# A change to a kernel

A Trainium2 kernel in raw Bass. Each change is traced through the code before it is run; then its result is given, and at the end why.

## The inputs

From the reference program:

~~~python
D_MODEL = 1024
BATCH = 1
SEQ = 512
DEPTH = 2
GRID_W = 64
CTX_LEN = 256
N_MIXERS = 4
MIX_DIFF, MIX_GMLP, MIX_NATTEN, MIX_FOURIER = 0, 1, 2, 3
CTX_READERS = (MIX_DIFF, MIX_NATTEN)
EPS = 1e-6
NEG_INF = -1e30
ROPE_BASE = 10000.0
DA_HEADS = 8
DA_HEAD_DIM = 64
DA_V_DIM = 2 * DA_HEAD_DIM
DA_WIDTH = DA_HEADS * DA_V_DIM
DA_Q_BLOCK = 128
GM_CHUNK = 128
GM_GROUPS = 8
GM_WIDTH = 2 * D_MODEL
GM_GROUP_DIM = GM_WIDTH // GM_GROUPS
NA_HEADS = 16
NA_HEAD_DIM = D_MODEL // NA_HEADS
NA_WIDTH = NA_HEADS * NA_HEAD_DIM
NA_WIN_R = 8
NA_WIN_C = 16
NA_COL_BLOCK = 16
NA_COL_BAND = 2 * NA_COL_BLOCK
FN_GROUPS = 4
N_EXPERTS = 16
EXPERT_DIM = D_MODEL
EC_CAPACITY_FACTOR = 2
kernel_name = 'hybrid_diffusion_trunk'
_drawn_inputs = setup_inputs
def setup_inputs(seed: int = 0) -> dict:
    key = jax.random.key(seed)
    keys = iter(jax.random.split(key, 40))
    def nrm(shape, scale):
        return jax.random.normal(next(keys), shape, jnp.float32) * scale
    def gain(shape):
        return 1.0 + nrm(shape, 0.02)
    n_a, n_b, n_c, n_d = [len(range(kind, DEPTH, N_MIXERS)) for kind in range(N_MIXERS)]
    d = D_MODEL
    return {
        'x': nrm((BATCH, SEQ, d), 1.0),
        'c': nrm((BATCH, d), 1.0),
        'ctx': nrm((BATCH, CTX_LEN, d), 1.0),
        'c_ctx': nrm((d,), 1.0),
        'ada_w': nrm((DEPTH, d, 6 * d), 0.5 * d ** -0.5),
        'ada_b': nrm((DEPTH, 6 * d), 0.01),
        'mixer_norm_g': gain((DEPTH, d)),
        'moe_norm_g': gain((DEPTH, d)),
        'router_w': nrm((DEPTH, d, N_EXPERTS), d ** -0.5),
        'moe_w_gate': nrm((DEPTH, N_EXPERTS, d, EXPERT_DIM), d ** -0.5),
        'moe_w_up': nrm((DEPTH, N_EXPERTS, d, EXPERT_DIM), d ** -0.5),
        'moe_w_down': nrm((DEPTH, N_EXPERTS, EXPERT_DIM, d), EXPERT_DIM ** -0.5),
        'da_w_in': nrm((n_a, d, 3 * DA_WIDTH), d ** -0.5),
        'da_lambda_q1': nrm((n_a, DA_HEAD_DIM), 0.1),
        'da_lambda_k1': nrm((n_a, DA_HEAD_DIM), 0.1),
        'da_lambda_q2': nrm((n_a, DA_HEAD_DIM), 0.1),
        'da_lambda_k2': nrm((n_a, DA_HEAD_DIM), 0.1),
        'da_subln_g': gain((n_a, DA_V_DIM)),
        'da_w_out': nrm((n_a, DA_WIDTH, d), DA_WIDTH ** -0.5),
        'gm_w_in': nrm((n_b, d, 2 * GM_WIDTH), d ** -0.5),
        'gm_v_g': gain((n_b, GM_WIDTH)),
        'gm_w_s': nrm((n_b, GM_GROUPS, GM_CHUNK, GM_CHUNK), GM_CHUNK ** -0.5),
        'gm_b_s': 1.0 + nrm((n_b, GM_GROUPS, GM_CHUNK), 0.02),
        'gm_w_out': nrm((n_b, GM_WIDTH, d), GM_WIDTH ** -0.5),
        'na_w_in': nrm((n_c, d, 3 * NA_WIDTH), d ** -0.5),
        'na_rpb': nrm((n_c, NA_HEADS, 2 * NA_WIN_R - 1, 2 * NA_WIN_C - 1), 0.1),
        'na_w_out': nrm((n_c, NA_WIDTH, d), NA_WIDTH ** -0.5),
        'fn_w_out': nrm((n_d, d, d), d ** -0.5),
        'final_norm_g': gain((d,)),
    }
def setup_inputs(seed=0):
    import zlib
    import numpy as np
    out = dict(_drawn_inputs(seed))
    spreads = {}
    factors = {'ada_b': 3.028,
     'mixer_norm_g': 6.823,
     'moe_norm_g': 6.159,
     'da_lambda_q1': 6.556,
     'da_lambda_k1': 8.0,
     'da_lambda_q2': 6.363,
     'da_lambda_k2': 8.0,
     'da_subln_g': 8.0,
     'gm_v_g': 8.0,
     'gm_b_s': 8.0,
     'final_norm_g': 2.719}
    for name, (base, spread) in spreads.items():
        noise = np.random.default_rng([zlib.crc32(name.encode()), seed]).standard_normal(out[name].shape)
        drawn = base * np.exp(spread * noise) if base else spread * noise
        out[name] = jnp.asarray(drawn.astype(out[name].dtype))
    for name, factor in factors.items():
        out[name] = (out[name] * factor).astype(out[name].dtype)
    return out
~~~

## The kernel

This version passes the check below. Parts that the changes do not touch are left out, as marked.

~~~python
from contextlib import ExitStack
import numpy as np
import concourse.bass as bass
from concourse import mybir
F32 = mybir.dt.float32
F32R = mybir.dt.float32r
BF16 = mybir.dt.bfloat16
I32 = mybir.dt.int32
ALU = mybir.AluOpType
ACT = mybir.ActivationFunctionType
AX = mybir.AxisListType
P = 128
D = 1024
DT = D // P
# ... lines 15 to 44 left out
def shape_constants():
    cos, sin = rope_tables()
    ident = np.eye(P, dtype=np.float32)
    tri = np.triu(np.ones((P, P), np.float32))
# ... lines 49 to 51 left out
def build(nc, ctx, t, out):
    base = 16512
    def at(name, kb, shape, dt=F32):
        return nc.alloc_sbuf_tensor_at(name, shape, dt, offset=base + int(kb * KB))
# ... lines 56 to 62 left out
    def sem(name):
        return ctx.enter_context(nc.semaphore(name))
    XT = at("XT", 0, [P, DT, SEQ])
    ident = small("ident", [P, P])
    ones = small("ones", [P, P])
# ... lines 68 to 70 left out
    ones_b = small("ones_b", [P, P], BF16)
    CT1 = small("CT1", [P, R_N])
    CT2 = small("CT2", [P, 96])
    silu_c = small("silu_c", [P, DT, 32])
# ... lines 75 to 98 left out
    st4 = small("st4", [P, 2, TT])
    aff_c = small("aff_c", [P, 2])
    M8 = small("M8", [NE, 8])
    vsq = small("vsq", [P, TT, 4])
    XR = at("XR", 58, [P, TT, D])
    CR = at("CR", 74, [P, CT, D])
    CXT = at("CXT", 82, [P, DT, CTX])
    SQ0 = at("SQ0", 90, [P, DT, SEQ])
    SQC = at("SQC", 111, [P, DT, CTX])
    DGC = at("DGC", 119, [P, CT, P])
    ROWS1 = at("ROWS1", 106, [R_N, P])
    ROWS2 = at("ROWS2", 107, [96, P])
    TRI0 = at("TRI0", 108, [P, P])
    ROWX = at("ROWX", 202, [P, SEQ])
    ROWC = at("ROWC", 204, [P, CTX])
    U0 = at("U0", 58, [P, DT, SEQ])
    UC0 = at("UC0", 74, [P, DT, CTX])
# ... lines 116 to 122 stand in the diff
    st0l = [at(f"st0l_{i}", 174 + 8 * i, [P, 4, 256], F32R) for i in range(2)]
    QF = at("QF", 58, [P, HEADS, SEQ])
    KF = at("KF", 74, [P, HEADS, KEYS])
    VF = at("VF", 98, [P, KT, D])
    COS = at("COS", 198, [P, SEQ])
# ... lines 128 to 133 stand in the diff
    KB_ = [at(f"KB{i}", 132 + 16 * i, [P, 2, KEYS], F32R) for i in range(2)]
    AT = [at(f"AT{i}", 154 + 3 * i, [P, KT, P]) for i in range(2)]
    QD = at("QD", 42, [P, 2, SEQ])
    KD = at("KD", 201.5, [P, 2, KEYS])
    E = [at(f"E{i}", 162 + 6 * i, [P, 2, KEYS]) for i in range(4)]
    OSQ = [at(f"OSQ{i}", (160, 201)[i], [P, P]) for i in range(2)]
    VB = [at(f"VB{i}", (46, 198)[i], [P, KT, P]) for i in range(2)]
    OF = at("OF", 26, [P, HEADS, SEQ])
    DGA = [at("DGA0", 42, [P, TT, P]), at("DGA1", 44, [P, TT, P])]
    OHh = at("OHh", 122, [P, HEADS, SEQ], F32R)
    OHl = at("OHl", 138, [P, HEADS, SEQ], F32R)
    rawo = [at(f"rawo_{i}", (50, 54, 186, 190, 194, 50, 54, 186)[i], [P, 2, 512]) for i in range(8)]
    stoh = [at(f"stoh_{i}", 154 + 8 * i, [P, 2, 512], F32R) for i in range(2)]
    stol = [at(f"stol_{i}", 158 + 8 * i, [P, 2, 512], F32R) for i in range(2)]
    WR = 8
    ring = [at(f"ring_{i}", 26 + 16 * i, [P, 4, D]) for i in range(WR)]
    XTM = at("XTM", 154, [P, TT, D])
# ... lines 151 to 189 left out
    ROWF = at("ROWF", 74, [P, SEQ])
    bank = [ctx.enter_context(nc.psum_tensor(f"bank{i}", [P, 512], F32)) for i in range(2)]
    sc_a = ctx.enter_context(nc.psum_tensor("sc_a", [P, 1536], F32))
    sc_b = ctx.enter_context(nc.psum_tensor("sc_b", [P, 1536], F32))
    SCP = [sc_a, sc_b]
    PB = [bank[0][:, :], bank[1][:, :]] + [s[:, 512 * i:512 * i + 512] for s in SCP for i in range(3)]
    s_small = sem("small_loads_landed")
    s_xload = sem("x_landed")
    s_cload = sem("ctx_landed")
    s_unit = sem("streams_normed")
    s_const = sem("constants_ready")
    s_rowT = sem("rows_transposed")
    s_ct = sem("columns_copied")
    s_silu = sem("silu_c_ready")
    s_xtT = sem("stream_blocks_transposed")
    s_xtc = sem("stream_blocks_copied")
# ... lines 206 to 211 stand in the diff
    s_coef = sem("norm_coefficients_ready")
    s_dve = sem("vector_chain")
    s_act = sem("scalar_chain")
    class Norm:
        TOTAL = dict(squares=DT, parts=1, copied=1, sums=1, diag=1, spread=1, scaled=DT, hi=DT, lo=DT)
        sems = {k: sem(f"norm_{k}") for k in TOTAL}
        def __init__(self, before, applied_before):
            self.before, self.applied_before = before, applied_before
        def __getitem__(self, name):
            return self.sems[name]
        def __call__(self, name, n):
            summed = name in ("squares", "sums")
            return self.sems[name], n + self.TOTAL[name] * (self.before if summed else self.applied_before)
    nx, nc_, nm0, ng, nm1, nf = Norm(0, 0), Norm(1, 1), Norm(2, 2), Norm(3, 2), Norm(4, 3), Norm(5, 3)
    s_hi = sem("w_hi_ready")
    s_lo = sem("w_lo_ready")
# ... lines 228 to 235 left out
    s_gel = sem("v_activated")
# ... lines 237 to 248 left out
    HEAD_PIECES = 16
# ... lines 250 to 272 left out
    def pe_sums(pe, N, sq, rows):
        for d in range(DT):
            pe.wait_ge(*N("squares", d + 1))
            g = d % 4 * 32
            mm = nc.tensor.matmul(rows[g:g + 32, 0:sq.shape[2]], ones[:, 0:32], sq[:, d, :], start=(d < 4),
# ... lines 278 to 288 left out
    def pe_spread(pe, done, dg, acc, n):
        for i in range(n):
            mm = nc.tensor.matmul(acc[:, i * P:(i + 1) * P], ones[:, :], dg[:, i, :], start=True, stop=True)
        mm.then_inc(done, 1)
    def rsqrt(ch, sums, n, scale):
        v, y, a = nv[:, 0:n], ny[:, 0:n], na[:, 0:n]
        ch.link(nc.vector.tensor_scalar(v, sums, scale, EPS, ALU.mult, ALU.add))
        ch.link(nc.vector.tensor_scalar(y.bitcast(I32), v.bitcast(I32), 1, None, ALU.logical_shift_right))
        ch.link(nc.vector.tensor_scalar(y.bitcast(I32), y.bitcast(I32), -1.0, float(0x5F3759DF), ALU.mult, ALU.add))
        for _ in range(3):
            ch.link(nc.vector.tensor_tensor(a, y, y, ALU.mult))
            ch.link(nc.vector.scalar_tensor_tensor(a, a, -0.5, v, ALU.mult, ALU.mult))
            ch.link(nc.vector.scalar_tensor_tensor(y, a, 1.5, y, ALU.add, ALU.mult))
# ... lines 302 to 311 left out
    def sp_projections(sp):
        sp.dma_start(XR[:, :, :], t["x"][0].rearrange("(a p) n -> p a n", p=P)).then_inc(s_xload, 16)
        sp.dma_start(CR[:, :, :], t["ctx"][0].rearrange("(a p) n -> p a n", p=P)).then_inc(s_cload, 16)
        sp.wait_ge(s_cload, 16)
        for m in range(16):
            if m >= RA:
                sp.wait_ge(s_ada, m - RA + 1)
            c0 = m % 2 * 1024
            sp.dma_start(rawa[m % RA][:, :], t["ada_w"][0, m // 2 * P:m // 2 * P + P, c0:c0 + 1024]).then_inc(
                s_aland[m % RA], 16)
        with sp.Fori(0, 2) as body:
            for step in range(2):
                for kind, m, half in STEP:
                    if kind == "w":
                        k = step * 6 + m * 2 + half
                        sp.wait_ge(s_lo, body * 12 + (k + 1))
                        src = t["da_w_in"][0, half * 512:half * 512 + 512, :].rearrange("(a p) n -> p a n", p=P)
                        sp.dma_start(raww[k % RW_][:, :, :], src[:, :, bass.ds(body * 512 + (m * D + step * 256), 256)]
# ... lines 330 to 336 stand in the diff
                            s_aland[k % RA], 16)
    def pe_ada(pe, piece, m, landed, bank_=PB[7]):
        pe.wait_ge(*landed)
        for j in range(2):
            g = 2 * (m % 2) + j
            mm = nc.tensor.matmul(bank_[32 * g:32 * g + 32, :], silu_c[:, m // 2, :], piece[:, 512 * j:512 * j + 512],
                                  start=(m < 2), stop=(m >= 14))
        mm.then_inc(s_ada, 1)
    def pe_ada_columns(pe, n, bank_=PB[7]):
        pe.wait_ge(s_ads, n + 1)
        for b in range(4):
            mm = nc.tensor.transpose(bank_[:, b * P:(b + 1) * P], ADS[:, b * P:(b + 1) * P], ident[:, :])
        mm.then_inc(s_adt, 1)
    def pe_head(pe):
        pe.wait_ge(s_small, SMALL)
        pe.wait_ge(s_const, 3)
        nc.tensor.transpose(PB[0][:, 0:R_N], ROWS1[:, :], ident[0:R_N, 0:R_N]).then_inc(s_rowT, 1)
# ... lines 354 to 365 left out
            mm.then_inc(s_xtT, 1)
        pe_sums(pe, nx, SQ0, PB[5])
        pe_sums(pe, nc_, SQC, PB[6])
        pe.wait_ge(s_silu, 2)
        for n in range(16):
            pe_ada(pe, rawa[n % RA], n, (s_aland[n % RA], (n // RA + 1) * 16))
            if n == 0:
                pe_sums_by_token(pe, nx, ROWX, PB[4])
                pe_sums_by_token(pe, nc_, ROWC, PB[4][:, TT:])
            if n == 3:
                pe.wait_ge(*nx("diag", 1))
                pe_spread(pe, nx["spread"], DG0, PB[0], TT)
                pe.wait_ge(*nc_("diag", 1))
                pe_spread(pe, nc_["spread"], DGC, PB[3], CT)
        pe_ada_columns(pe, 0)
    def pe_projections(pe):
        with pe.Fori(0, 2) as body:
# ... lines 383 to 393 stand in the diff
                    for j in range(4):
                        kt, first, last = half * 4 + j, half == 0 and j == 0, half == 1 and j == 3
                        if m == 0:
                            pe.wait_ge(*nx("lo", kt + 1))
                            for h in range(2):
                                if first:
                                    pe.wait_ge(s_evv, body * 6 + (step * 3 + 2 + h))
                                w = slice(h * P, h * P + P)
                                mm = three(PB[h], wh[:, j, w], wl[:, j, w], H0h[:, kt, CTX:], H0l[:, kt, CTX:],
                                           first, last)
                        elif m == 1:
                            pe.wait_ge(*nc_("lo", kt + 1))
                            for h in range(2):
                                if first:
                                    pe.wait_ge(s_evk, body * 4 + (step * 2 + 1 + h))
                                w = slice(h * P, h * P + P)
                                for i in range(2):
# ... lines 411 to 413 left out
                        else:
                            for i in range(KT):
                                if first and i == 0:
                                    pe.wait_ge(s_evv, body * 6 + (step * 3 + 1))
                                if first and i in (2, 4):
                                    pe.wait_ge(s_evq, body * 4 + (step * 2 + i // 2))
# ... lines 420 to 424 left out
                pe_ada_columns(pe, body * 2 + (step + 1))
    def act_head(act):
# ... lines 427 to 434 left out
        for r in range(2):
            nc.scalar.activation(silu_c[:, :, r], CT1[:, 8 * r:8 * r + 8], ACT.Silu).then_inc(s_silu, 1)
# ... lines 437 to 440 left out
        act.wait_ge(s_ada, 16)
# ... lines 442 to 445 left out
    def act_projections(act):
        def hi(body, k):
            act.wait_ge(s_wland[k % RW_], body * 64 + (k // RW_ + 1) * 16)
            act.wait_ge(s_pw, body * 12 + (k + 1))
            nc.scalar.activation(st0h[k % 2][:, :, :], raww[k % RW_][:, :, :], ACT.Copy).then_inc(s_hi, 1)
        def copy_sums(body, k, r, banks, width, done):
            for i, b in enumerate(banks):
                if i == 0:
                    act.wait_ge(s_pw, body * 12 + (k + 3))
                    act.wait_ge(s_shuf, body * 8 + (r + 1))
                ins = nc.scalar.activation(QT[:, i * width:i * width + width], PB[b][:, 0:width], ACT.Copy)
            ins.then_inc(done, 1)
        with act.Fori(0, 2) as body:
            for step in range(2):
                k = step * 6
                for j in range(3):
                    hi(body, k + j)
                for h in range(2):
                    copy_sums(body, k + 1, step * 4 + h, (h,), SEQ, s_evq)
                for j in range(3, 6):
# ... lines 466 to 472 stand in the diff
        return nc.vector.tensor_tensor(dst.rearrange("p (g b) -> p g b", g=4), src,
                                       bias.rearrange("p (g b) -> p g b", g=4), ALU.add)
    def dve_coef(ch, n, scale_cols, gain_cols):
        ch.link(nc.vector.scalar_tensor_tensor(coef[:, n, :], scale_cols, 1.0, gain_cols, ALU.add, ALU.mult))
    def dve_head(dve, ch):
        dve.wait_ge(s_small, SMALL)
        nc.vector.tensor_copy(tri[:, :], TRI0[:, :]).then_inc(s_const, 1)
        ch.link(nc.vector.tensor_tensor(lam4[:, 0:4:2, :], lam4[:, 0:4:2, :], lam4[:, 1:4:2, :], ALU.mult))
        nc.vector.tensor_reduce(lam_s[:, 0:2], lam4[:, 0:4:2, :], AX.X, ALU.add).then_inc(s_lamr, 1)
        for n in range(12):
            dve.wait_ge(s_xtT, n + 1)
            dst = XT[:, n, :] if n < 8 else CXT[:, 2 * (n - 8):2 * (n - 8) + 2, :].rearrange("p a n -> p (a n)")
            nc.vector.tensor_copy(dst, PB[n % 4]).then_inc(s_xtc, 1)
        dve.wait_ge(s_lam, 1)
        ch.link(nc.vector.scalar_tensor_tensor(neg_lam[:, :], lam_s[:, 3:4], -LAM_INIT, lam_s[:, 2:3], ALU.add,
                                               ALU.subtract))
# ... lines 489 to 502 left out
        ch.link(dve_modulation(MOD[:, 0, 0:16], 0, CT2[:, 0:16]))
        dve_coef(ch, 0, MOD[:, 0, 8:16], CT1[:, R_MIX:R_MIX + 8])
        nc.vector.scalar_tensor_tensor(coef[:, 1, :], MODC[:, 8:16], 1.0, CT1[:, R_MIX:R_MIX + 8], ALU.add,
                                       ALU.mult).then_inc(s_mod, 1)
        dve.wait_ge(s_mod, 1)
        dve.wait_ge(s_unit, 2 * DT)
        for N, u, n, c0, B in ((nx, U0, 0, CTX, MOD[:, 0, :]), (nc_, UC0, 1, 0, MODC[:, :])):
            for d in range(DT + 1):
                c = slice(c0, c0 + u.shape[2])
                if d < DT:
                    nc.vector.tensor_scalar(u[:, d, :], u[:, d, :], coef[:, n, d:d + 1], B[:, d:d + 1], ALU.mult,
                                            ALU.add).then_inc(N["scaled"], 1)
                if d < DT and N is nc_:
                    dve.wait_ge(*N("scaled", d + 1))
                    nc.vector.tensor_copy(H0h[:, d, c], u[:, d, :]).then_inc(N["hi"], 1)
                if d > 0:
                    dve.wait_ge(*N("hi", d))
# ... lines 520 to 528 stand in the diff
                    dve.wait_ge(s_rope, body * 8 + (idx + 1))
                    lat = QT[:, 0:SEQ] if kind == 0 else QT[:, CTX:]
                    head = bass.ds(body * 4 + (step * 2 + h), 1)
                    if kind == 0:
                        dst = QF[:, head, :].rearrange("p a n -> p (a n)")
                    else:
                        dst = KF[:, head, CTX:].rearrange("p a n -> p (a n)")
                        nc.vector.tensor_scalar(KF[:, head, 0:CTX].rearrange("p a n -> p (a n)"), QT[:, 0:CTX], 1.0, None,
                                                ALU.mult)
                    nc.vector.tensor_tensor(dst, lat, COS[:, :], ALU.mult).then_inc(s_cos, 1)
                    nc.vector.stream_shuffle(RT[:, :], lat, [(i + 16) % 32 for i in range(32)]).then_inc(s_shuf, 1)
# ... lines 540 to 545 stand in the diff
                    nc.vector.tensor_scalar(dst, PB[b].rearrange("p (a n) -> p a n", a=2), 1.0, None, ALU.mult).then_inc(
                        s_evv, 1)
                dve.wait_ge(s_adt, body * 2 + (step + 2))
                c = (step + 1) * 16
                dst = MOD[:, bass.ds(body, 1), c:c + 16].rearrange("p a n -> p (a n)")
                dve_modulation(dst, 0, CT2[:, bass.ds(body * 48 + c, 16)]).then_inc(s_mod, 1)
    def pool_head(pool):
        nc.gpsimd.memset(ones[:, :], 1.0).then_inc(s_const, 1)
        nc.gpsimd.memset(silu_c[:, :, :], 0.0).then_inc(s_const, 1)
        nc.gpsimd.memset(ones_b[:, 0:32], 1.0).then_inc(s_lo, RW_)
# ... lines 556 to 562 stand in the diff
        def lo(body, k):
            pool.wait_ge(s_hi, body * 12 + (k + 1))
            nc.gpsimd.tensor_tensor(st0l[k % 2][:, :, :], raww[k % RW_][:, :, :], st0h[k % 2][:, :, :],
                                    ALU.subtract).then_inc(s_lo, 1)
        def sine(body, r):
            pool.wait_ge(s_shuf, body * 8 + (r + 2))
            nc.gpsimd.tensor_tensor(RT[:, :], RT[:, :], SIN[:, :], ALU.mult).then_inc(s_sin, 1)
        with pool.Fori(0, 2) as body:
            for step in range(2):
                for j in range(3):
                    lo(body, step * 6 + j)
                for h in range(2):
                    sine(body, step * 4 + h)
                for j in range(3, 6):
                    lo(body, step * 6 + j)
                for h in range(2):
                    sine(body, step * 4 + 2 + h)
# ... lines 580 to 595 left out
    PROJ_ADA = HEAD_PIECES + 64
# ... lines 597 to 622 left out
    def pe_attention(pe):
        pe.wait_ge(s_evv, 3 + 12)
        pe.wait_ge(s_evk, 2 + 4 * 2)
        pe.wait_ge(s_mod, 5)
        def slot(base, h, qt):
# ... lines 628 to 654 left out
                for kt in range(KT):
                    mm = nc.tensor.transpose((PB[0], rest)[kt // 4][:, kt % 4 * P:kt % 4 * P + P], src[:, 0, kt * P:kt * P + P],
                                             ident[:, :])
                    if kt in (3, 5):
                        mm.then_inc((s_tra, s_trb)[kt // 4], 1)
            if due(base, h, qt, 4):
                dst = rest[:, bass.ds(s + (SUMS0 - 4), 1)]
                nc.tensor.matmul(dst, OSQ[qt % 2][:, :], ones[:, 0:1], start=True, stop=True,
                                 skip_group_check=True).then_inc(s_sub, 1)
            if due(base, h, qt, 3):
                if qt == 3:
                    pe.wait_ge(s_vb, base + (h + 1))
                v = VB[h] if qt == 3 else VB[1 - h]
                for kt in range(KT):
                    mm = nc.tensor.matmul(rest[:, PV0:PV0 + P], v[:, kt, :], AT[(qt - 3) % 2][:, kt, :],
                                          start=(kt == 0), stop=(kt == KT - 1), skip_group_check=True)
                mm.then_inc(s_pv, 1)
# ... lines 672 to 678 stand in the diff
            if due(base, h, qt, 2):
                if due(base, h, qt, 5):
                    act.wait_ge(s_pv, s - 4)
                act.wait_ge(s_tra, s - 1)
                src = PB[0].rearrange("p (a n) -> p a n", a=4)
                nc.scalar.activation(AT[qt % 2][:, 0:4, :], src, ACT.Copy).then_inc(s_at, 1)
            if due(base, h, qt, 0):
                if due(base, h, qt, 4):
                    act.wait_ge(s_trb, s - 3)
                act.wait_ge(s_bias, s + 1)
                for j in range(2):
                    ins = nc.scalar.activation(E[qt][:, j, :], SCP[qt % 2][:, j * KEYS:(j + 1) * KEYS], ACT.Exp,
                                               bias=row_bias[:, qt % 2, j:j + 1], scale=HD ** -0.5,
                                               accum_out=row_sum[:, qt % 2, j:j + 1])
                ins.then_inc(s_exp, 1)
            if due(base, h, qt, 3):
                if due(base, h, qt, 5):
                    act.wait_ge(s_sub, s - 4)
                act.wait_ge(s_pv, s - 2)
            if due(base, h, qt, 2):
                act.wait_ge(s_trb, s - 1)
                src = rest[:, 0:2 * P].rearrange("p (a n) -> p a n", a=2)
                nc.scalar.activation(AT[qt % 2][:, 4:6, :], src, ACT.Copy).then_inc(s_at, 1)
            if due(base, h, qt, 3):
                nc.scalar.activation(OSQ[(qt - 3) % 2][:, :], rest[:, PV0:PV0 + P], ACT.Square)
                q = (qt - 3) % TT
                dst = OF[:, bass.ds(base + (h - (qt < 3)), 1), q * P:q * P + P].rearrange("p a n -> p (a n)")
                nc.scalar.activation(dst, rest[:, PV0:PV0 + P], ACT.Copy).then_inc(s_osq, 1)
        over_heads(act, slot)
    def sp_attention(sp):
        def both_halves(h):
            for src, dst, done in ((KF, KD, s_dupk), (QF, QD, s_dupq)):
                for j in range(2):
                    for half in range(2):
# ... lines 713 to 719 stand in the diff
            sp.wait_ge(s_qkl, h * 2)
            both_halves(bass.ds(h, 1))
    def dve_hi(b, n):
        dst, src = ((KA[b], KD), (QP[b], QD))[n]
        nc.vector.tensor_copy(dst[:, :, :], src[:, :, :]).then_inc(s_qkh, 1)
    def dve_attention(dve):
        dve.wait_ge(s_pw, PROJ_PW)
        dve.wait_ge(s_dupk, 64)
        dve_hi(0, 0)
        dve.wait_ge(s_dupq, 64)
        dve_hi(0, 1)
        dve.wait_ge(s_qkh, 2)
        low = QP[0][HD:P, :, :]
        nc.vector.tensor_tensor(low, QD[HD:P, :, :], low, ALU.subtract).then_inc(s_qkl, 1)
        def slot(base, h, qt):
            s = base * TT + (TT * h + qt)
            par = qt % 2
# ... lines 737 to 745 left out
            if due(base, h, qt, 1):
# ... lines 747 to 758 left out
                nc.vector.scalar_tensor_tensor(e[:, 0, :], e[:, 1, :], row_ratio[:, par, 1:2], e[:, 0, :], ALU.mult,
                                               ALU.add).then_inc(s_comb, 1)
# ... lines 761 to 763 left out
                dve_hi(1 - h, qt - 1)
        over_heads(dve, slot)
    def pool_attention(pool):
        pool.wait_ge(s_pw, PROJ_PW)
        pool.wait_ge(s_sin, 16)
        def lo(count, b):
            pool.wait_ge(s_qkh, count + 1)
            nc.gpsimd.tensor_tensor(KB_[b][:, :, :], KD[:, :, :], KA[b][:, :, :], ALU.subtract).then_inc(s_qkl, 1)
            pool.wait_ge(s_qkh, count + 2)
            pool.wait_ge(s_qkl, count + 1)
            low = QP[b][HD:P, :, :]
            nc.gpsimd.tensor_tensor(low, QD[HD:P, :, :], low, ALU.subtract).then_inc(s_qkl, 1)
            pool.wait_ge(s_qkl, count + 2)
        def v_of_head(b, columns, count):
            nc.gpsimd.tensor_copy(VB[b][:, :, :], VF[:, :, columns]).then_inc(s_vb, 1)
            pool.wait_ge(s_vb, count)
        pool.wait_ge(s_qkh, 1)
# ... lines 781 to 787 stand in the diff
        with pool.Fori(1, HEADS // 2) as body:
            for h in range(2):
                lo(body * 4 + 2 * h, h)
                pool.wait_ge(s_pv, body * (2 * TT) + (TT * h - TT))
                v_of_head(h, bass.ds(body * (2 * P) + h * P, P), body * 2 + (h + 1))
    s_oland = [sem(f"w_out_landed_{i}") for i in range(8)]
    s_ohi = sem("w_out_hi_ready")
    s_olo = sem("w_out_lo_ready")
    s_opw = sem("w_out_piece_used")
    s_dga = sem("head_factors_on_diagonal")
    s_osp = sem("head_factors_spread")
    s_on = sem("head_output_normed")
    s_ohh = sem("head_output_hi_ready")
    s_ohl = sem("head_output_lo_ready")
    s_xo = sem("attention_added_to_stream")
    def split_piece(act, n, src, hi, landed, used, done):
        act.wait_ge(*landed)
        if n >= 2:
            act.wait_ge(used, n - 1)
        nc.scalar.activation(hi, src, ACT.Copy).then_inc(done, 1)
# ... lines 808 to 814 stand in the diff
                sp.wait_ge(s_olo, n - 4)
            src = t["da_w_out"][0, n % 4 * 256:n % 4 * 256 + 256, n // 4 * 512:n // 4 * 512 + 512]
            sp.dma_start(rawo[n][:, :, :], src.rearrange("(a p) n -> p a n", p=P)).then_inc(s_oland[n], 16)
    SPREAD = (PB[2], PB[1])
    def pe_spread_head(pe, h):
        pe.wait_ge(s_dga, h + 1)
        if h >= 2:
            pe.wait_ge(s_on, h - 1)
        pe_spread(pe, s_osp, DGA[h % 2], SPREAD[h % 2], TT)
    def pe_out_projection(pe):
        pe.wait_ge(s_exp, SLOTS)
        for n in range(8):
            chunk, kp = n // 4, n % 4
            pe.wait_ge(s_olo, n + 1)
            if n == 4:
                pe.wait_ge(s_on, HEADS)
            for j in range(2):
# ... lines 832 to 898 left out
    def dve_add_to_stream(dve, used, layer, gate, banks, done):
        for d in range(DT):
# ... lines 901 to 903 left out
            nc.vector.scalar_tensor_tensor(XT[:, d, :], PB[banks[d // 4] + d % 4], g, XT[:, d, :], ALU.mult,
                                           ALU.add).then_inc(done, 1)
    PAIRS = NE // 2
    PIECES = 12
    class Signals:
        KINDS = dict(
# ... lines 910 to 920 left out
            acc=("outputs_added", PAIRS * DT))
# ... lines 922 to 943 left out
        S = ME[L]
# ... lines 945 to 951 left out
            load(0, r)
        for r in range(WR, TURN):
            sp.wait_ge(*S("used", r - WR + 1))
            load(0, r)
        with sp.Fori(1, PAIRS // 2) as b:
            for r in range(TURN):
                sp.wait_ge(*S("used", b * TURN + (r - WR + 1)))
                load(b, r)
    FREE = [(4, 5, 6, 7, 0, 1, 2, 3), (0, 1, 2, 3, 4, 5, 6, 7)]
    CONST0 = TT * NE
    SUM0 = CONST0 + NE
    BLOCK = (2, 3, 4, 0)
    def sp_last_sweep(sp):
        n = len(adap)
        for m in range(16):
            if m == 0:
                sp.wait_ge(s_olo, 6)
# ... lines 969 to 975 stand in the diff
    def pe_moe_head(pe, L, N, added):
        S, F = ME[L], FREE[L]
        pe.wait_ge(*S("rwc", 3))
        for d in range(DT):
            pe.wait_ge(added, max(d, 1) + 1)
            g, h = d % 4 * 32, (d + 2) % 4 * 32
            nc.tensor.matmul(PB[F[1]][g:g + 32, :], rw_pad[:, d, :], XT[:, d, :], start=(d < 4), stop=(d >= 4))
            pe.wait_ge(*N("squares", d + 1))
            mm = nc.tensor.matmul(PB[F[0]][h:h + 32, :], ones[:, 0:32], SQ[:, d, :], start=(d < 4), stop=(d >= 4))
        mm.then_inc(S["parts"], 1)
        small = PB[F[5]]
        nc.tensor.matmul(small[:, CONST0:CONST0 + NE], ones[:, :], const_lg[:, :], start=True, stop=True,
                         skip_group_check=True)
        pe.wait_ge(*S("pc0", 1))
        for i in range(TT):
            nc.tensor.matmul(small[:, SUM0 + i:SUM0 + i + 1], SUMC[:, i * P:i * P + P], select[:, 0:1], start=False,
                             stop=True, skip_group_check=True)
# ... lines 993 to 997 left out
        def tokens(n):
            i, half = n % TT, n // TT
            if n >= 4:
                pe.wait_ge(*S("tm", n - 3))
            for j in range(4):
                mm = nc.tensor.transpose(PB[F[BLOCK[n % 4]]][:, j * P:j * P + P],
                                         XT[:, half * 4 + j, i * P:i * P + P], ident[:, :])
# ... lines 1005 to 1011 left out
        def last_sweep(pieces):
            for m in pieces:
                pe_ada(pe, adap[m % 4], m, (s_aland[m % 4], (PROJ_ADA // RA + m // 4 + 1) * 16), PB[F[7]])
# ... lines 1015 to 1025 left out
        for i in range(TT):
            for j in range(i + 1):
                mm = nc.tensor.matmul(PB[F[5]][:, i * NE:i * NE + NE], tri[:, :] if j == i else ones_b[:, :],
# ... lines 1029 to 1033 left out
        if L == 0:
            pe_ada_columns(pe, 5, PB[F[7]])
            pe.wait_ge(s_mod, 6)
# ... lines 1037 to 1044 left out
    def pe_scatter(pe, S, i):
        for d in range(DT):
# ... lines 1047 to 1050 left out
            if d >= 2:
                pe.wait_ge(*S("acc", i * DT + (d - DT - 1)))
# ... lines 1053 to 1055 left out
    def pe_moe(pe, L):
        S = ME[L]
        def pair(b, c, first, last):
            i = b * 2 + c
            for a in range(2):
                for m in range(3):
                    if m == 2:
                        if a == 0:
# ... lines 1064 to 1069 left out
                            if not first:
                                pe.wait_ge(*S("acc", i * DT))
                            for e in range(2):
                                for j in range(TT):
                                    for half in range(2):
                                        mm = nc.tensor.matmul(PB[6][half * 64:half * 64 + 64, e * NE:e * NE + NE],
# ... lines 1076 to 1095 left out
                    for half in range(2):
                        if m == 0 and a == 0:
                            pe.wait_ge(*S(("xsa", "xsb")[half], i + 1))
                        r = c * PIECES + a * 6 + m * 2 + half
                        pe.wait_ge(*S("land", b * (TURN // WR * 16) + (r // WR + 1) * 16, r % WR))
                        for j in range(4):
                            for n in range(2):
                                k = half * 4 + j
                                if m < 2:
                                    x = XS[:, k, a * 64:a * 64 + 64]
                                else:
                                    x = HIDT[:, j, half * 64:half * 64 + 64]
# ... lines 1108 to 1113 left out
    def act_moe_head(act, L, N, added):
        S, F = ME[L], FREE[L]
        act_squares(act, N, XT, SQ, SEQ, (added, lambda d: d + 1))
        act.wait_ge(*S("parts", 1))
        nc.scalar.activation(LOGC[:, :], PB[F[1]], ACT.Copy).then_inc(S["pc1"], 1)
        def tokens(n):
            act.wait_ge(*S("hb", n + 1))
            i, half = n % TT, n // TT * 512
            nc.scalar.activation(XTM[:, i, half:half + 512], PB[F[BLOCK[n % 4]]], ACT.Copy,
                                 scale=ny[:, i:i + 1]).then_inc(S["tm"], 1)
        act.wait_ge(*S("soft", 2))
        nc.scalar.activation(LG[:, :, :], LG[:, :, :], ACT.Exp).then_inc(S["soft"], 1)
        act.wait_ge(*S("fac", 1))
        tokens(0)
        act.wait_ge(*S("afft", 1))
        nc.scalar.activation(WK[:, :], PB[F[6]][0:NE, :], ACT.Copy).then_inc(S["wk"], 1)
        for n in range(1, 2 * TT):
# ... lines 1131 to 1137 stand in the diff
        act.wait_ge(*S("gath", count * 2 - 1))
        for d in range(4):
            ins = nc.scalar.activation(XS[:, d, :], PB[4][:, d * P:d * P + P], ACT.Identity,
                                       bias=MOD[:, L, 24 + d:25 + d], scale=coef[:, 2 + 2 * L, d:d + 1])
        ins.then_inc(S["xsa"], 1)
    def act_moe(act, L):
        S = ME[L]
        def pair(b, c, first, last):
            i = b * 2 + c
            for a in range(2):
                act.wait_ge(*S("used", i * PIECES + (6 * a + 2)))
                if not first or a == 1:
                    act.wait_ge(*S("hid", i * 2 + a))
                nc.scalar.activation(SG[:, :], PB[0], ACT.Silu).then_inc(S["sg"], 1)
                if a == 0:
                    act.wait_ge(*S("smt", i + 1))
                    nc.scalar.activation(SM[:, :], PB[3], ACT.Copy).then_inc(S["sm"], 1)
# ... lines 1155 to 1171 left out
                for half in range(2):
                    rows, cols = slice(half * 64, half * 64 + 64), slice(half * 512, half * 512 + 512)
                    nc.scalar.activation(YS[a * 64:a * 64 + 64, cols], PB[2][rows, :], ACT.Copy,
                                         scale=aff_c[rows, a:a + 1]).then_inc(S["ys"], 1)
                    if a == 1:
                        act.wait_ge(*S("ys", i * 4 + (3 + half)))
# ... lines 1178 to 1187 left out
    def dve_router_weights(ch, L):
        S = ME[L]
# ... lines 1190 to 1199 left out
        nc.vector.tensor_reduce(const_lg[:, :], shift_rw.rearrange("p a n -> p n a"), AX.X, ALU.add).then_inc(
            S["rwc"], 1)
    def dve_moe_head(dve, ch, L, N, added):
        S, F = ME[L], FREE[L]
# ... lines 1204 to 1209 left out
        for i in range(TT):
            lg = sums[:, i * NE:i * NE + NE]
            ins = nc.vector.scalar_tensor_tensor(LG[:, i, :], lg, ny[:, i:i + 1], const_lg[:, :], ALU.mult, ALU.add)
# ... lines 1213 to 1220 left out
        ch.link(nc.vector.tensor_reduce(st4[:, 1, :], LG[:, :, :], AX.X, ALU.add))
# ... lines 1222 to 1239 left out
        if L == 0:
            dve.wait_ge(s_adt, 6)
            dve_modulation(MOD[:, 1, 0:16], 0, CT2[:, 48:64], PB[F[7]]).then_inc(s_mod, 1)
    def dve_gathered(dve, L, count):
        S = ME[L]
        dve.wait_ge(*S("gath", count * 2))
        for d in range(4, DT):
            ins = nc.vector.tensor_scalar(XS[:, d, :], PB[5][:, (d - 4) * P:(d - 3) * P], coef[:, 2 + 2 * L, d:d + 1],
                                          MOD[:, L, 24 + d:25 + d], ALU.mult, ALU.add)
        ins.then_inc(S["xsb"], 1)
    def dve_moe(dve, L):
        S = ME[L]
        def add(i):
            for d in range(DT):
# ... lines 1254 to 1256 left out
                nc.vector.scalar_tensor_tensor(XT[:, d, :], PB[6 + d % 2], MOD[:, L, 40 + d:41 + d], XT[:, d, :],
                                               ALU.mult, ALU.add).then_inc(S["acc"], 1)
        def pair(b, c, first, last):
            i = b * 2 + c
            for a in range(2):
# ... lines 1262 to 1266 left out
                if a == 0 and not first:
                    add(i)
# ... lines 1269 to 1273 left out
            for half in range(2):
                cols = slice(half * 512, half * 512 + 512)
                dve.wait_ge(*S("yh", i * 2 + (1 + half)))
# ... lines 1277 to 1280 left out
        add(PAIRS)
# ... lines 1282 to 1322 left out
    def pe_gmlp(pe):
# ... lines 1324 to 1331 left out
        with pe.Fori(0, 2) as body:
            for c in range(2):
                if c == 1:
                    pe.wait_ge(s_wc, 2)
                for n in range(4):
                    pe.wait_ge(s_glo, body * 8 + (c * 4 + n + 1))
                    for j in range(2):
                        kt = 2 * n + j
                        pe.wait_ge(*ng("lo", kt + 1))
                        for i in range(TT):
                            if kt == 0:
                                pe.wait_ge(s_gel, body * 8 + (c * 4 + i + 1))
# ... lines 1344 to 1347 left out
        for c in range(4):
            for n in range(4):
                pe.wait_ge(s_glo, V_PIECES + c * 4 + n + 1)
                for j in range(2):
                    kt = 2 * n + j
                    for m in range(4):
                        if kt == 0:
                            if c == 0:
                                pe.wait_ge(s_gel, V_AHEAD + 8 + m + 1)
# ... lines 1357 to 1362 left out
            for m in range(4):
                f = 4 * c + m
                if c == 0:
                    pe.wait_ge(s_gel, V_AHEAD + 16)
# ... lines 1367 to 1391 left out
    def act_gmlp(act):
# ... lines 1393 to 1395 left out
        act_squares(act, ng, XT, SQ1, SEQ, (ME[0]["acc"], lambda d: (PAIRS - 1) * DT + d + 1))
# ... lines 1397 to 1405 left out
        def v_tile(c, i):
# ... lines 1407 to 1410 left out
            nc.scalar.activation(v, src, ACT.Gelu_apprx_tanh).then_inc(s_gel, 1)
            act.wait_ge(s_gel, V_AHEAD + n + 1)
# ... lines 1413 to 1429 left out
    def dve_gmlp(dve, ch):
# ... lines 1431 to 1436 left out
        dve.wait_ge(*ME[0]("acc", PAIRS * DT))
        for d in range(DT + 1):
# ... lines 1439 to 1441 left out
            if d > 0:
                dve.wait_ge(*ng("hi", d))
                nc.vector.scalar_tensor_tensor(H1l[:, d - 1, :], U1[:, d - 1, :], MOD[:, 1, d - 1:d],
                                               H1h[:, d - 1, :], ALU.add, ALU.subtract).then_inc(ng["lo"], 1)
        dve.wait_ge(s_vsq, 16)
        ch.link(nc.vector.tensor_reduce(nv[:, 0:TT], vsq[:, :, :], AX.X, ALU.add))
# ... lines 1448 to 1451 left out
        for f in range(GW // P):
# ... lines 1453 to 1456 left out
            for i in range(TT):
                tok = slice(i * P, i * P + P)
                ins = nc.vector.scalar_tensor_tensor(buf[:, tok], PB[4 + f % 4][:, tok], CT1[:, R_VG + f:R_VG + f + 1],
                                                     BSB[:, f // 2, :], ALU.mult, ALU.add)
# ... lines 1461 to 1469 left out
        for d in range(DT):
            if d % 4 == 0:
                dve.wait_ge(s_gused, V_PIECES + U_PIECES + 8 * (d // 4 + 1))
            nc.vector.scalar_tensor_tensor(XT[:, d, :], PB[d], MOD[:, 1, 16 + d:17 + d], XT[:, d, :], ALU.mult,
                                           ALU.add).then_inc(s_xg, 1)
# ... lines 1475 to 1481 left out
    def act_final(act):
        act_squares(act, nf, XT, FSQ, SEQ, (ME[0]["acc"], lambda d: (2 * PAIRS - 1) * DT + d + 1))
# ... lines 1484 to 1491 left out
    def dve_final(dve, ch):
        for d in range(4):
            dve.wait_ge(*ME[1]("acc", (PAIRS - 1) * DT + d + 1))
# ... lines 1495 to 1623 left out
~~~

## The check

Each version is built for the chip and then run in the instruction-level simulator with its race detector on. The run must end, and the outputs must be finite and agree with the reference within bounds. A version can fail by a data race, a semaphore race, a deadlock, NaN or inf, wrong values, a read of memory that it has not written, or a refusal by the build. The simulator fills memory that was never written with NaN and refuses most reads of bytes that still belong to an earlier tile.

## Change 1, to the kernel above

~~~diff
--- before.py
+++ after.py
@@ -116,7 +116,7 @@
     DG0 = at("DG0", 109, [P, TT, P])
     H0h = at("H0h", 122, [P, DT, KEYS], F32R)
     H0l = at("H0l", 146, [P, DT, KEYS], F32R)
-    RA, RW_ = 8, 3
+    RA, RW_ = 4, 3
     rawa = [at(f"rawa_{i}", 26 + 4 * i, [P, 1024]) for i in range(RA)]
     raww = [at(f"raww_{i}", 186 + 4 * i, [P, 4, 256]) for i in range(RW_)]
     st0h = [at(f"st0h_{i}", 170 + 8 * i, [P, 4, 256], F32R) for i in range(2)]
@@ -128,6 +128,7 @@
     SIN = at("SIN", 200, [P, SEQ])
     QT = at("QT", 202, [P, KEYS])
     RT = at("RT", 205, [P, SEQ])
+    ada_acc = at("ada_acc", 42, [P, 2048])
     ADS = small("ADS", [P, SEQ])
     QP = [at(f"QP{i}", 122 + 16 * i, [P, 2, SEQ], F32R) for i in range(2)]
     KA = [at(f"KA{i}", 126 + 16 * i, [P, 2, KEYS], F32R) for i in range(2)]
@@ -206,6 +207,8 @@
     s_aland = [sem(f"ada_landed_{i}") for i in range(RA)]
     s_wland = [sem(f"w_landed_{i}") for i in range(RW_)]
     s_ada = sem("ada_piece_used")
+    s_adv = sem("ada_piece_added")
+    s_asum = sem("ada_rows_summed")
     s_ads = sem("ada_sums_copied")
     s_adt = sem("ada_sums_transposed")
     s_mod = sem("modulation_ready")
@@ -330,7 +333,7 @@
                                      ).then_inc(s_wland[k % RW_], 16)
                     else:
                         k = step * 16 + m
-                        sp.wait_ge(s_ada, body * 32 + (HEAD_PIECES + k - RA + 1))
+                        sp.wait_ge(s_adv, body * 32 + (k + 1))
                         kt, c0 = m // 2, (step + 1) * 2048 + m % 2 * 1024
                         src = t["ada_w"][bass.ds(body, 1), kt * P:(kt + 1) * P, c0:c0 + 1024]
                         sp.dma_start(rawa[k % RA][:, :], src.rearrange("a p n -> p (a n)")).then_inc(
@@ -383,11 +386,14 @@
             for step in range(2):
                 for kind, m, half in STEP:
                     if kind == "a":
-                        k = step * 16 + m
-                        if m == 0:
-                            pe.wait_ge(s_mod, body * 2 + (step + 1))
-                        pe_ada(pe, rawa[k % RA], m, (s_aland[k % RA], body * 64 + (HEAD_PIECES // RA + k // RA + 1) * 16))
                         continue
+                    if (m, half) == (2, 1):
+                        pe.wait_ge(s_mod, body * 2 + (step + 1))
+                        pe.wait_ge(s_adv, body * 32 + (RA + 16 * (step + 1)))
+                        for g in range(4):
+                            mm = nc.tensor.matmul(PB[7][32 * g:32 * g + 32, :], ones[:, 0:32],
+                                                  ada_acc[:, 512 * g:512 * g + 512], start=True, stop=True)
+                        mm.then_inc(s_asum, 1)
                     k = step * 6 + m * 2 + half
                     wh, wl = st0h[k % 2], st0l[k % 2]
                     pe.wait_ge(s_lo, body * 12 + (RW_ + k + 1))
@@ -466,7 +472,7 @@
                     hi(body, k + j)
                 for h in range(2):
                     copy_sums(body, k + 3, step * 4 + 2 + h, (2 + 2 * h, 3 + 2 * h), 384, s_evk)
-                act.wait_ge(s_ada, body * 32 + (HEAD_PIECES + 16 * (step + 1)))
+                act.wait_ge(s_asum, body * 2 + (step + 2))
                 nc.scalar.activation(ADS[:, :], PB[7], ACT.Copy).then_inc(s_ads, 1)
     def dve_modulation(dst, r, bias, bank_=PB[7]):
         src = bank_.rearrange("p (b g r) -> p g b r", b=4, g=4)[:, :, :, r]
@@ -520,9 +526,23 @@
                     nc.vector.tensor_tensor(H0l[:, d - 1, c], u[:, d - 1, :], H0h[:, d - 1, c], ALU.subtract).then_inc(
                         N["lo"], 1)
     def dve_projections(dve):
+        def ada(body, step, pieces):
+            for m in pieces:
+                k = step * 16 + m
+                acc, c = ada_acc[:, m % 2 * 1024:m % 2 * 1024 + 1024], silu_c[:, m // 2, 0:1]
+                dve.wait_ge(s_aland[k % RA], body * (32 // RA * 16) + (HEAD_PIECES // RA + k // RA + 1) * 16)
+                if m < 2:
+                    dve.wait_ge(s_asum, body * 2 + (step + 1))
+                    nc.vector.tensor_scalar(acc, rawa[k % RA][:, :], c, None, ALU.mult).then_inc(s_adv, 1)
+                else:
+                    dve.wait_ge(s_adv, body * 32 + (RA + k - 1))
+                    nc.vector.scalar_tensor_tensor(acc, rawa[k % RA][:, :], c, acc, ALU.mult, ALU.add).then_inc(
+                        s_adv, 1)
         with dve.Fori(0, 2) as body:
             for step in range(2):
                 for r in range(4):
+                    if r % 2 == 0:
+                        ada(body, step, (range(5), range(5, 11))[r // 2])
                     kind, h = r // 2, r % 2
                     idx = step * 4 + r
                     dve.wait_ge((s_evq, s_evk)[kind], body * 4 + (kind * 2 + step * 2 + h + 1))
@@ -540,6 +560,7 @@
                     dve.wait_ge(s_cos, body * 8 + (idx + 1))
                     dve.wait_ge(s_sin, body * 8 + (idx + 1))
                     nc.vector.tensor_tensor(dst, dst, RT[:, :], ALU.add).then_inc(s_rope, 1)
+                ada(body, step, range(11, 16))
                 dve.wait_ge(s_pw, body * 12 + (step * 6 + 8))
                 for i, b in enumerate((6, 0, 1)):
                     dst = VF[:, 2 * i:2 * i + 2, bass.ds(body * 512 + step * 256, 256)]
@@ -556,7 +577,9 @@
         nc.gpsimd.memset(ones_b[:, 32:64], 1.0).then_inc(s_pw, 2)
         nc.gpsimd.memset(ones_b[:, 64:96], 1.0).then_inc(s_evv, 3)
         nc.gpsimd.memset(ones_b[:, 96:112], 1.0).then_inc(s_evk, 2)
-        nc.gpsimd.memset(ones_b[:, 112:120], 1.0).then_inc(s_gel, 8)
+        nc.gpsimd.memset(ones_b[:, 112:116], 1.0).then_inc(s_gel, 8)
+        nc.gpsimd.memset(ones_b[:, 116:118], 1.0).then_inc(s_adv, RA)
+        nc.gpsimd.memset(ones_b[:, 118:120], 1.0).then_inc(s_asum, 1)
         nc.gpsimd.memset(ones_b[:, 120:124], 1.0).then_inc(s_shuf, 1)
         nc.gpsimd.memset(ones_b[:, 124:128], 1.0).then_inc(s_rope, 1)
     def pool_projections(pool):
@@ -672,7 +695,7 @@
         over_heads(pe, slot)
     def act_attention(act):
         act.wait_ge(s_pw, PROJ_PW)
-        act.wait_ge(s_ada, PROJ_ADA)
+        act.wait_ge(s_asum, 1 + 4)
         def slot(base, h, qt):
             s = base * TT + (TT * h + qt)
             rest = rest_bank(base)
@@ -713,7 +736,7 @@
                         sp.dma_start(dst[half * HD:half * HD + HD, j, :],
                                      src[j * HD:j * HD + HD, h, :].rearrange("p a n -> p (a n)")).then_inc(done, 16)
         sp.wait_ge(s_rope, 1 + 16)
-        sp.wait_ge(s_ada, PROJ_ADA)
+        sp.wait_ge(s_asum, 1 + 4)
         both_halves(slice(0, 1))
         sp_out_projection(sp, range(5))
         with sp.Fori(1, HEADS) as h:
@@ -781,7 +804,7 @@
         nc.gpsimd.tensor_tensor(KB_[0][:, :, :], KD[:, :, :], KA[0][:, :, :], ALU.subtract).then_inc(s_qkl, 1)
         pool.wait_ge(s_qkl, 2)
         pool.wait_ge(s_evv, 3 + 12)
-        pool.wait_ge(s_ada, PROJ_ADA)
+        pool.wait_ge(s_asum, 1 + 4)
         v_of_head(0, slice(0, P), 1)
         lo(2, 1)
         v_of_head(1, slice(P, 2 * P), 2)
@@ -808,7 +831,7 @@
     def sp_out_projection(sp, pieces):
         for n in pieces:
             if n == 0:
-                sp.wait_ge(s_ada, PROJ_ADA)
+                sp.wait_ge(s_asum, 1 + 4)
                 sp.wait_ge(s_lo, RW_ + 24)
                 sp.wait_ge(s_rope, 1 + 16)
             if n > 4:
@@ -969,7 +992,7 @@
             if m == 3:
                 sp.wait_ge(*ME[0]("parts", 1))
             if m >= n:
-                sp.wait_ge(s_ada, PROJ_ADA + m - n + 1)
+                sp.wait_ge(s_ada, HEAD_PIECES + m - n + 1)
             c0 = m % 2 * 1024
             sp.dma_start(adap[m % n][:, :], t["ada_w"][1, m // 2 * P:m // 2 * P + P, c0:c0 + 1024]).then_inc(
                 s_aland[m % n], 16)
@@ -1131,7 +1154,7 @@
             tokens(n)
         act_gathered(act, L, 1)
         if L == 0:
-            act.wait_ge(s_ada, PROJ_ADA + 16)
+            act.wait_ge(s_ada, HEAD_PIECES + 16)
             nc.scalar.activation(ADS[:, :], PB[F[7]], ACT.Copy).then_inc(s_ads, 1)
     def act_gathered(act, L, count):
         S = ME[L]
~~~

### Trace

1. Hunks in order.
- RA 8→4, so `rawa` spans 26..42 KB.
- New `ada_acc` at 42..50 KB.
- New semaphores `s_adv` and `s_asum`.
- The SP "a" load waits on `s_adv` instead of `s_ada`.
- PE drops its per-piece ada matmuls and adds four ones-matmuls into PB[7] before weight piece (2,1).
- ACT waits `s_asum` before copying ADS.
- DVE gains `ada()` in three groups: 5, 6 and 5 pieces.
- Pool pre-increments `s_adv` by 4 and `s_asum` by 1, splitting the `s_gel` memset.
- The attention and w_out guards become `s_asum` 5.
- The last sweep counts from HEAD_PIECES.

2. Arithmetic of the replacement. Piece m holds rows kt = m//2 and columns m%2*1024. DVE multiplies by `silu_c[:, m // 2, 0:1]`, the latent conditioning column, and accumulates in half m%2. PE sums partitions with `ones[:, 0:32]` for g = 0..3 over columns 512g. The old g was 2*(m%2)+j, the same columns. All 32 rows of a quadrant now hold the sum, and `dve_modulation(dst, 0, ...)` reads row 0 of each. Values agree.

3. Operands. `c` is a [P,1] fp32 pointer scalar in SBUF, which the Trainium skill's page on DVE scalar operands allows. The inputs start at partition 0. The four outputs occupy separate quadrants of bank 7, each with start and stop, so no accumulation group is disturbed.

4. Does the in-place accumulation race on DVE? Piece m waits `s_adv >= body*32 + (RA + k - 1)`. For k=2 that is 5, meaning piece 0 is added; for k=15 it is 18, pieces 0..13; for body 1, k=31 it is 66, pieces through global 61. The previous writer of the same half is always k-2. This holds.

5. Is `ada_acc` overwritten before PE has summed it? At m<2 DVE waits `s_asum` body*2+step+1: 1 (prefill), then 2, 3, 4, each meaning the previous step's sum is done. PE waits `s_adv` 20, 36, 52, 68, which are all 16 pieces of each step. `s_asum` ends at 5. QD (42..46) and VB[0] (46..49) overlap `ada_acc`; their writers, SP and Pool, wait `s_asum` 5. Closed.

6. PB[7]. PE waits `s_mod` body*2+step+1 before the four matmuls, so DVE's previous read is finished. ACT copies after `s_asum` body*2+step+2, and the transposes wait `s_ads`. PE, ACT and DVE take bank 7 in turn.

7. Landing counts. The head gives each of four slots 4 loads (64). DVE waits body*128 + (4 + k//4 + 1)*16: 80 for k=0, 192 for k=31, 320 for body 1, k=31. The last sweep on PE waits (80//4 + m//4 + 1)*16 = 336 at m=0, and 20 earlier loads per slot make 320. `s_ada` stands at 16 when that sweep starts, so HEAD_PIECES+m-n+1 is right.

8. Deadlock? SP's load k needs piece k-4 added. Pieces 5..10 wait on DVE behind r=0 and 1, which need `s_evq`, hence weight pieces 0 and 1. Pieces 11..15 sit behind r=2 and 3, hence weight pieces 2 and 3. So load 9 must follow weight load 1, and load 15 must follow weight load 3, in STEP. STEP is in left-out lines; an interleaved list meets this. PE at (2,1) needs 16 pieces, none of which needs weight piece 5 consumed, so no cycle appears there.

9. The slot reuse across the head boundary. The removed wait was `s_ada >= body*32 + (HEAD_PIECES + k - RA + 1)`. At RA=4, body 0, k=0 it would have been 13: head piece 12 used. The new wait is `s_adv >= 1`. Who supplies that 1? The memset on `ones_b[:, 116:118]` gives 4 at the start of the kernel, with no relation to PE. So k = 0..3 pass on the prefill alone.

10. What else orders SP there? The head loop's last wait is m=15: `s_ada >= 12`, pieces 0..11 used. Slots 0..3 then hold head pieces 12..15, which PE still has to read through `pe_ada(pe, rawa[n % RA], n, ...)`. Loads k = 0..3 write `rawa[0..3]`. Load 4 needs `s_adv` 5, a DVE add that follows `dve_head` and its modulation, so it is ordered after all head pieces. Only loads 0..3 are exposed.

11. Could a weight load placed earlier close it? Weight load k waits `s_lo >= k+1`, and `s_lo` is prefilled with RW_=3, so weight loads 0, 1 and 2 order nothing after PE's reads. Weight load 3 needs `s_lo` 4, Pool's `lo(0)`, which follows ACT's `hi(0)`, behind `act.wait_ge(s_ada, 16)` in `act_head`. So the hazard is closed only if STEP puts at least four of its six weight pieces before the first "a". With 16 ada pieces to spread among six weights, and DVE needing five ada pieces before it handles the query sums of weight pieces 0 and 1, the first "a" most plausibly stands earlier. STEP itself is unseen.

12. Consequence under such a STEP. With `s_ada` at 12, SP issues head load 15, one to three weight loads, and then the load into `rawa[0]`, while PE may still be on piece 12. The write races the matmul's read. The page on DMA also says that two DMAs in flight on one semaphore can satisfy a wait early: `s_aland[0]` could collect counts from head load 12 and the new load. The unordered overwrite of the buffer is the more direct fault.

13. Remaining places. The prefills cannot be confused with later increments: DVE's first add waits for `s_asum` 1 and a landing, and PE's first sum needs `s_adv` 20. `s_gel` still gets 8. The semaphore count falls by two.

14. Weighing. Arithmetic, bank 7, `ada_acc` and later counts close. The open place is the handover of `rawa[0..3]` from the head's PE reads to the first projection loads, where the only wait is met by a Pool prefill. Unless STEP hides it behind the fourth weight load, a data race is the forecast, met first at the load for k=0.

Verdict before the run: it fails with a data race (chance of passing: 32 in 100).

### Result

The version failed with a data race.

~~~text
RaceCondition: Single-core race (core 0)
WRITE(rawa_0_103) without proper synchronization with prior op READ(rawa_0_103) which is PE instruction #103, but this WRITE is only synchronized with PE instructions through #102. The current op is SDMA packets on HWDGE queue of SP (qSPDynamicHW) engines 0,1,2,3,4,5,6,7,8,9,10,11,12,13,14,15 (#19 on engine 0).
Prior Instruction I-1356 :  PE Matmult wait:S[ada_landed_0]>=64 out=[dt.float32@sc_b_set+1024:[[1536, 32], [1, 512]]] in=[dt.float32@rawa_0_103_set:[[1024, 128], [1, 512]], dt.float32@silu_c_58_set+192:[[256, 128], [1, 32]]] start_tensor_calc=False stop_tensor_calc=False tile_size=(128, 32) tile_position=(0, 0) 
Current Instruction I-274 :  SP DMACopy out=[dt.float32@rawa_0_103_set:[[1024, 128], [1, 1024]], R64[SP_bcreg0_lo:SP_bcreg0_hi]] in=[dt.float32@in_ada_w_dram_set:R[SP_tmp_272][[6144, 128], [1, 1024]], R64[SP_bcreg0_lo:SP_bcreg0_hi]] queue=qSPDynamicHW mode=Copy oob_is_err=True cce_op=AluOpType.bypass single_packet=False ant_dge_precooked=True  update:S[ada_landed_0]+=16
~~~

## Trying a fix

Step 12 found this fault. The Matmult's `ada_landed_0>=64` and `silu_c` offset 192 identify head piece 12, still read when SP's DMACopy writes `rawa_0`. SP needs `s_ada` 16 before projection loads; waiting once ahead of the loop covers all four slots.

~~~diff
--- before.py
+++ after.py
@@ -323,4 +323,5 @@
             sp.dma_start(rawa[m % RA][:, :], t["ada_w"][0, m // 2 * P:m // 2 * P + P, c0:c0 + 1024]).then_inc(
                 s_aland[m % RA], 16)
+        sp.wait_ge(s_ada, HEAD_PIECES)
         with sp.Fori(0, 2) as body:
             for step in range(2):
~~~

All 16 head loads are issued before the new wait, so PE can reach `s_ada` 16 without a projection load. That count orders the reads of pieces 12 to 15, and their waits for 64, before any refill. Later refills follow `s_adv`. No count or buffer changes. The remaining risk is a fault hidden behind the first one, such as an unseen order in STEP or a left-out wait; the printed counts close. Chance of passing: 86 in 100.

The patched version deadlocked.

~~~text
DeadlockException: Deadlock detected!
simulate(): machine quiescent with 22 timeline(s) still parked — deadlock:
  Core 0: SP waits for DVE, DVE waits for ACT, ACT waits for SP.
  The program has branches, so an instruction said to be still to come may never run.
  Core 0: SP is stuck at I-11919 (FusedRegOps, just before kernel.py:340): ada_piece_added (Sem118) is 15 and must be >= 16. DVE I-9109 (TensorScalarPtr, kernel.py:537) adds 1 on each pass of its loop, and DVE is stuck in that loop at I-9206; 31 more instructions would add to it.
  Core 0: DVE is stuck at I-9206 (RegisterAlu, just before kernel.py:557): k_sums_copied (Sem139) is 2 and must be >= 3. ACT I-7397 (Activation, kernel.py:463) would add 1, but comes 4 instructions after I-7389, where ACT is stuck; 3 more instructions would add to it.
[cut]
~~~

### A second try, on top of the first

The first fault is gone; it hid a deadlock from the change's own piece grouping. SP's line waits for `ada_piece_added` 16, so this is load k=15. At 15, the prefill of 4 plus eleven adds, pieces 0 to 10 are done. Load 15 needs piece 11, in `range(11, 16)`, behind key sums. DVE's line waits for `k_sums_copied` 3 at r=2; it stands at its prefill, 2. ACT issues that copy only after `hi` for weights 3 to 5 and waits for SP, so a weight load, likely k=5, follows load 15 in the unseen STEP. Step 8 counted weight pieces 2 and 3 only. Piece 11 must precede r=2. Moving it into the second group keeps SP's slot guard intact; its load is already issued when DVE stops.

~~~diff
--- before.py
+++ after.py
@@ -544,5 +544,5 @@
                 for r in range(4):
                     if r % 2 == 0:
-                        ada(body, step, (range(5), range(5, 11))[r // 2])
+                        ada(body, step, (range(5), range(5, 12))[r // 2])
                     kind, h = r // 2, r % 2
                     idx = step * 4 + r
@@ -562,5 +562,5 @@
                     dve.wait_ge(s_sin, body * 8 + (idx + 1))
                     nc.vector.tensor_tensor(dst, dst, RT[:, :], ALU.add).then_inc(s_rope, 1)
-                ada(body, step, range(11, 16))
+                ada(body, step, range(12, 16))
                 dve.wait_ge(s_pw, body * 12 + (step * 6 + 8))
                 for i, b in enumerate((6, 0, 1)):
~~~

Piece 11 raises `s_adv` to 16 before the key sums, so SP can issue load 15 and the remaining weight load. ACT then finishes `hi(5)` and copies the keys, and pieces 12 to 15 follow. Each step still adds sixteen pieces in order, so sums, counts and addresses stay. The second step and body repeat the same spacing. What remains is a later race or stale count that neither run reached, most likely at the handover to attention. Chance of passing: 79 in 100.

The patched version passed the check.

The runs confirm both parts: with the `s_ada` wait the race was not reported again, and with piece 11 moved the deadlock went too; no run tested the move alone, and the patched version was not run on a chip. The faults are cured, with more order than needed: load 0 needs only head piece 12 used, a count of 13, and the wait before the loop also holds any weight loads that the left-out STEP places ahead of the first "a" load.

## Why change 1 failed

The race follows from the code: a count that Pool's prefill has already supplied orders nothing after PE's reads, yet slots 0..3 still hold head pieces 12..15 when the loop starts. In the passing kernel `s_ada` >= HEAD_PIECES + k - RA + 1, 9 at k = 0 with eight slots, covered slot 0's last head piece, 8. From k = 4 on, `s_adv` implies a DVE add of the slot's previous load.

The deadlock has its own rule: an add that a load waits for must not stand behind a result that needs a load issued after that one. ACT runs `hi` for pieces 3 to 5 before the key copies, and each `hi` waits for its landing. With SP held at load 15 and ACT waiting for SP, weight load 5 comes later in STEP.

A chip would be exposed to the race too: the Trainium skill's overview calls unsynchronised access to one memory a real hazard, and the DMA could replace weights that PE is reading.

The trace in hindsight. The forecast was right, with the real cause. Steps 9 and 10 decided it. Step 11 rested on the left-out STEP; the race shows that fewer than four weight loads stood before the first "a" load.

Step 8 asks too little in "load 9 must follow weight load 1, and load 15 must follow weight load 3", so its "an interleaved list meets this" does not follow. ACT also runs `hi` for pieces 0..2 before the query copies, so the right weight loads are 2 and 5. The deadlock shows that STEP meets the first need and not the second: pieces 5 to 10 were added, but weight load 5 was still to come. The race had stopped the first run before that. In the patched version load 15 needs only weight load 2. Step 12's early fill of `s_aland[0]` is not reported by the race message and stays possible in the failing version; the `s_ada` wait rules it out.

To carry over. When a buffer's consumer moves to another engine and the reuse wait moves to a new prefilled semaphore, check that the first trips, which the prefill alone satisfies, are still ordered, by a wait of their own or by an earlier one, after the old consumer's last reads of the slots that they refill. Recheck this with the new slot count. Then follow each later reuse wait through every engine in front of the add it needs, and check that none waits for a load issued after it.
